# A change to a kernel

A Trainium2 kernel in raw Bass. Each change is traced through the code before it is run; then its result is given, and at the end why.

## The inputs

From the reference program:

~~~python
D_MODEL = 1024
BATCH = 1
SEQ = 1024
DEPTH = 1
DEC_BATCH = 1
DEC_SEQ = 64
PAST_LEN = 1024
CHUNK = 64
WINDOW = 128
WINDOW_CHUNKS = WINDOW // CHUNK
HEAD_DIM = 64
ATTN_HEADS = 8
KV_HEADS = 2
ATTN_GROUP = ATTN_HEADS // KV_HEADS
RET_HEADS = 8
RET_HEAD_DIM = 64
ATTN_WIDTH = ATTN_HEADS * HEAD_DIM
KV_WIDTH = KV_HEADS * HEAD_DIM
RET_WIDTH = RET_HEADS * RET_HEAD_DIM
MIX_WIDTH = ATTN_WIDTH + RET_WIDTH
IN_WIDTH = ATTN_WIDTH + 2 * KV_WIDTH + 4 * RET_WIDTH
PEER_HEADS = 8
PEER_KEYS = 128
PEER_EXPERTS = PEER_KEYS * PEER_KEYS
PEER_QDIM = 256
PEER_HALF = PEER_QDIM // 2
PEER_TOPK = 16
PEER_BLOCK = 128
EPS = 1e-6
NEG_INF = -1e30
kernel_name = "hymba_swa_retention_peer_stream_step"
_drawn_inputs = setup_inputs
def setup_inputs(seed: int = 0) -> dict:
    key = jax.random.key(seed)
    ks = jax.random.split(key, 18)
    f32 = jnp.float32
    nrm = lambda k, shape, scale: jax.random.normal(k, shape, f32) * scale
    return {
        "x_prompt": nrm(ks[0], (BATCH, SEQ, D_MODEL), 1.0),
        "x_sample": nrm(ks[1], (DEC_BATCH, DEC_SEQ, D_MODEL), 1.0),
        "cache_attn_k": nrm(ks[2], (DEPTH, DEC_BATCH, WINDOW, KV_HEADS, HEAD_DIM), 1.0),
        "cache_attn_v": nrm(ks[3], (DEPTH, DEC_BATCH, WINDOW, KV_HEADS, HEAD_DIM), 1.0),
        "state_ret": nrm(ks[4], (DEPTH, DEC_BATCH, RET_HEADS, RET_HEAD_DIM, RET_HEAD_DIM), 1.0),
        "attn_norm_g": 1.0 + nrm(ks[5], (DEPTH, D_MODEL), 0.01),
        "w_in": nrm(ks[6], (DEPTH, D_MODEL, IN_WIDTH), D_MODEL ** -0.5),
        "attn_sinks": nrm(ks[7], (DEPTH, ATTN_HEADS), 0.5),
        "ret_norm_g": 1.0 + nrm(ks[8], (DEPTH, RET_WIDTH), 0.01),
        "w_out": nrm(ks[9], (DEPTH, MIX_WIDTH, D_MODEL), MIX_WIDTH ** -0.5),
        "ffn_norm_g": 1.0 + nrm(ks[10], (DEPTH, D_MODEL), 0.01),
        "peer_w_q": nrm(ks[11], (DEPTH, D_MODEL, PEER_HEADS * PEER_QDIM), D_MODEL ** -0.5),
        "peer_sub_keys": nrm(ks[12], (DEPTH, PEER_HEADS, 2, PEER_KEYS, PEER_HALF), PEER_HALF ** -0.5),
        "peer_u": nrm(ks[13], (DEPTH, PEER_EXPERTS, D_MODEL), D_MODEL ** -0.5),
        "peer_v": nrm(ks[14], (DEPTH, PEER_EXPERTS, D_MODEL), 0.5),
        "final_norm_g": 1.0 + nrm(ks[15], (D_MODEL,), 0.01),
    }
def setup_inputs(seed=0):
    import zlib
    import numpy as np
    out = dict(_drawn_inputs(seed))
    spreads = {}
    factors = {'attn_sinks': 77.236, 'ret_norm_g': 55.908, 'final_norm_g': 187.697, 'ffn_norm_g': 20.294}
    for name, (base, spread) in spreads.items():
        noise = np.random.default_rng([zlib.crc32(name.encode()), seed]).standard_normal(out[name].shape)
        drawn = base * np.exp(spread * noise) if base else spread * noise
        out[name] = __import__('jax').numpy.asarray(drawn.astype(out[name].dtype))
    for name, factor in factors.items():
        out[name] = (out[name] * factor).astype(out[name].dtype)
    return out
~~~

## The kernel

This version passes the check below. Parts that the changes do not touch are left out, as marked.

~~~python
from contextlib import ExitStack
import numpy as np
import concourse.bass as bass
from concourse import mybir
ALU = mybir.AluOpType
ACT = mybir.ActivationFunctionType
F32 = mybir.dt.float32
I32 = mybir.dt.int32
U32 = mybir.dt.uint32
AX_X = mybir.AxisListType.X
P = 128
D = 1024
KC = D // P
CHUNK = 64
WINDOW = 128
HD = 64
HEADS = 8
KVH = 2
RH = 8
AW = HEADS * HD
KVW = KVH * HD
RW = RH * HD
IN_W = AW + 2 * KVW + 4 * RW
C_KA, C_VA = AW, AW + KVW
C_QR = AW + 2 * KVW
C_KR, C_VR, C_GT = C_QR + RW, C_QR + 2 * RW, C_QR + 3 * RW
PH = 8
NKEY = 128
TOPK = 16
HC = 2 * PH
EPS = 1e-6
SLOTS = PH * TOPK
PROMPT_BLOCKS = 8
NBLK = PROMPT_BLOCKS + 1
SAMPLE = PROMPT_BLOCKS
MASKED_DIST = 1e30 * 256
WCOLS = 512
N_IN, N_OUT, N_Q = -(-IN_W // WCOLS), D // WCOLS, 2 * PH * 128 // WCOLS
WRING = 3
EARLY = 4
# ... lines 41 to 43 left out
WTBUF = 2
WORK = 6144
RING = 14
# ... lines 47 to 54 left out
W_PIECES = pieces()
# ... lines 56 to 61 left out
SLOPES = [2.0 ** (-8.0 * (h + 1) / HEADS) for h in range(HEADS)]
# ... lines 63 to 73 left out
PHASES = [
# ... lines 75 to 86 left out
PIECE = 16
# ... lines 88 to 94 left out
class Planner:
# ... lines 96 to 126 left out
    def phase(self, us, vs, split, share):
# ... lines 128 to 131 left out
        begun = self.count
# ... lines 133 to 144 left out
    for blocks, us, vs in PHASES:
# ... lines 146 to 159 left out
class Pace:
    NORM, PIECE, ATTN, PEER = 6, 7.2, 55, 105
    BEGUN_PEER = (58, 103)
    SPARE = 6
    def __init__(self, blocks, items):
        g = len(blocks)
        begun = blocks == PHASES[1][0]
# ... lines 167 to 183 left out
        self.begun = begun
# ... lines 185 to 190 left out
def shape_constants():
# ... lines 192 to 197 left out
    scale = HD ** -0.5
# ... lines 199 to 201 left out
    gin = np.zeros((P, RH // 2, P))
    gout = np.zeros((P, 2, RH))
    gblk = np.zeros((P, 2, RH // 2))
    for h in range(RH):
        g = np.exp(lg[h])
        decay[:, h % 2, h // 2] = np.where(seen, g ** np.abs(i - j), 0.0) * scale
        half = slice(HD * (h % 2), HD * (h % 2) + HD)
# ... lines 209 to 218 left out
def hymba_peer_program(nc, x_prompt, x_sample, cache_attn_k, cache_attn_v, state_ret, attn_norm_g, w_in,
# ... lines 220 to 225 left out
    def w_piece(n):
        name, p, half = W_PIECES[n]
# ... lines 228 to 235 left out
    with ExitStack() as ctx:
# ... lines 237 to 243 left out
        dist, ident, iota16 = cv[0], cv[6], cv[5]
        decay = cv[1].rearrange("p (e a i) -> p e a i", e=2, a=RH // 2)
        gin = cv[2].rearrange("p (a i) -> p a i", i=P)
        gout = cv[3].rearrange("p (s h) -> p s h", s=2)
# ... lines 248 to 251 left out
        g_ret = sb("g_ret", [P, RW])
        sinks = sb("sinks", [P, HEADS])
        wbuf = sb("wbuf", [P, WRING, KC // 2 * WCOLS])
        keysT = sb("keysT", [P, HC, NKEY])
        ring = sb("ring", [P, RING, D])
        x_in = sb("x_in", [P, 2, D])
        h_nat = sb("h_nat", [P, D])
# ... lines 259 to 264 left out
        early = ring[:, 2:5, :].rearrange("p r n -> p (r n)")
        x_of = {0: ring[:, 0, :]}
        act_of = {0: ring[:, 1, :].rearrange("p (k t) -> p k t", t=P)}
        proj_of, pq_of = {0: early[:, 0:IN_W]}, {0: early[:, 0:HC * P]}
        for blocks, _, _ in PHASES[1:]:
            for g, b in enumerate(blocks):
                x_of[b], act_of[b] = x_in[:, g, :], actT[:, g]
                proj_of[b] = wide[:, g * IN_W:(g + 1) * IN_W]
# ... lines 273 to 279 left out
        KW = WINDOW + P
        scores = part(HEADS * KW).rearrange("p (h k) -> p h k", h=HEADS)
        qT = part(AW).rearrange("p (j q) -> p j q", q=P)
        qrT = part(RW).rearrange("p (a q) -> p a q", q=P)
        krT = part(RW).rearrange("p (a q) -> p a q", q=P)
        qrTs = part(RW).rearrange("p (a q) -> p a q", q=P)
        k_dec = part(RW)
        gate_e = part(RW)
        retP = part(RH * P).rearrange("p (e a i) -> p e a i", e=2, a=RH // 2)
        off[0] = HEADS * KW
        probsT = part(HEADS * KW).rearrange("p (h s q) -> p h s q", h=HEADS, s=2)
# ... lines 291 to 296 stand in the diff
        top_f = part(HC * TOPK).rearrange("p (c k) -> p c k", k=TOPK)
        pos_f = part(2 * SLOTS).rearrange("p (s n) -> p s n", s=2)
        half_f = part(2 * SLOTS).rearrange("p (s n) -> p s n", s=2)
        expert_f = part(SLOTS)
        top_v = part(HC * TOPK).rearrange("p (c k) -> p c k", k=TOPK)
        best_v = part(PH * TOPK).rearrange("p (h k) -> p h k", k=TOPK)
        top_i = part(HC * TOPK).bitcast(U32).rearrange("p (c k) -> p c k", k=TOPK)
# ... lines 304 to 309 left out
        cache_kT = sb("cache_kT", [P, WINDOW])
        kT_win = sb("kT_win", [P, WINDOW + P])
        v_prev = sb("v_prev", [P, KVW])
        cache_k = sb("cache_k", [P, KVW])
        cache_v = sb("cache_v", [P, KVW])
        state = sb("state", [P, RH // 2, 2 * HD])
        state_s = sb("state_s", [P, RH // 2, HD])
        state_p = sb("state_p", [P, RH // 2, HD])
        stats = sb("stats", [P, 8, HEADS])
        row_max, neg_max, sink_e, den, rden, r_sum, r_var, r_std = (stats[:, i, :] for i in range(8))
# ... lines 320 to 323 left out
        u_gate = sb("u_gate", [P, UBUF, SLOTS])
        hidden = sb("hidden", [P, SLOTS])
        weight = sb("weight", [P, SLOTS])
        weightT = sb("weightT", [P, WTBUF, P])
        spread = sb("spread", [P, 2 * PIECE * 32 + 31])
        x1_v = sb("x1_v", [P, D])
# ... lines 330 to 335 stand in the diff
        keys_in = sem("keys_in")
        x_landed = [sem(f"x_landed{g}") for g in range(3)]
        w_landed = [sem(f"w_landed{i}") for i in range(WRING)]
        x1_stored = [sem(f"x1_stored{g}") for g in range(3)]
        sample_packed = sem("sample_packed")
        x1_in = sem("x1_in")
# ... lines 342 to 345 left out
        vec_step = sem("vec_step")
        act_step = sem("act_step")
        cleared = sem("cleared")
# ... lines 349 to 351 left out
        kv_carried = sem("kv_carried")
# ... lines 353 to 355 left out
        in_done, proj_ready = sem("in_done"), sem("proj_ready")
        qk_tr, qk_ready = sem("qk_tr"), sem("qk_ready")
        scores_done, scores_read = sem("scores_done"), sem("scores_read")
        max_ready, exp_ready, gate_exp = sem("max_ready"), sem("exp_ready"), sem("gate_exp")
        ret_done, retP_ready = sem("ret_done"), sem("retP_ready")
        or_done, kv_done, or_read = sem("or_done"), sem("kv_done"), sem("or_read")
        state_ready = sem("state_ready")
        var_ready, sd_ready = sem("var_ready"), sem("sd_ready")
        probs_tr, probsT_ready = sem("probs_tr"), sem("probsT_ready")
        ctx_done, mixed_ready = sem("ctx_done"), sem("mixed_ready")
        mix_tr, mixT_ready = sem("mix_tr"), sem("mixT_ready")
# ... lines 367 to 397 left out
        class Chain:
            def __init__(self, eng, own):
                self.eng, self.own, self.count, self.last = eng, own, {}, None
            def put(self, ins, signal=None):
                signal = signal or self.own
                ins.then_inc(signal, 1)
                self.count[signal.name] = self.count.get(signal.name, 0) + 1
                self.last = (signal, self.count[signal.name])
            def settle(self):
                self.eng.wait_ge(*self.last)
# ... lines 408 to 420 left out
        def _(sp):
            def load_piece(blocks, n):
# ... lines 423 to 425 left out
                elif n >= WRING:
                    name, p, half = W_PIECES[n - WRING]
                    if half == 0:
                        firsts = sum(h == 0 for _, _, h in W_PIECES[:n - WRING + 1])
                        grp = next(i for i, phase in enumerate(PHASES) if phase[0] == blocks)
                        sp.wait_ge(half_used, grp * (N_IN - 1 + N_OUT + N_Q) + firsts)
                    elif name == "w_in":
                        sp.wait_ge(in_done, N_IN * b0 + (p + 1) * G)
# ... lines 434 to 458 left out
            def store_window_and_state(b):
                T = rows(b)
                sp.wait_ge(proj_ready, N_IN * NBLK)
                for c, old, dst_p, dst_s in ((C_KA, cache_k, new_k_prompt, new_k_sample),
                                             (C_VA, cache_v, new_v_prompt, new_v_sample)):
                    dst = (dst_s if b == SAMPLE else dst_p)[0, 0].rearrange("t h d -> t (h d)")
                    sp.dma_start(dst[WINDOW - T:WINDOW, :], proj_of[b][0:T, c:c + KVW]).then_inc(side_stored, 16)
                    if b == SAMPLE:
                        sp.wait_ge(cache_in, 64)
                        sp.dma_start(dst[0:WINDOW - T, :], old[T:WINDOW, :]).then_inc(side_stored, 16)
                sp.wait_ge(state_ready, b + 1)
                dst = (new_s_sample if b == SAMPLE else new_s_prompt)[0, 0].rearrange("(a e) d f -> e d a f", e=2)
                for e in range(2):
                    half = slice(HD * e, HD * e + HD)
                    src = state[half, :, half] if b == SAMPLE else state_p[half, :, :]
                    sp.dma_start(dst[e], src).then_inc(side_stored, 16)
            th = Threader(nothing)
            for n_phase, (blocks, _, _) in enumerate(PHASES):
# ... lines 477 to 483 left out
                if b0 == 0:
                    load_x(0)
                    sp.dma_start(const[:], tables).then_inc(consts_in, 16)
                    for t, src in ((g_attn, attn_norm_g[0]), (g_ffn, ffn_norm_g[0]), (g_ret, ret_norm_g[0]),
                                   (sinks, attn_sinks[0]), (g_fin, final_norm_g)):
                        sp.dma_start(t[:], src.partition_broadcast(P)).then_inc(consts_in, 16)
# ... lines 490 to 494 left out
                    for e in range(2):
                        half = slice(HD * e, HD * e + HD)
                        sp.dma_start(state_s[half, :, :], old[e]).then_inc(cache_in, 16)
# ... lines 498 to 524 left out
        def _(pool):
            pool.memset(spread[:], 0.0).then_inc(cleared, 1)
            pool.memset(weight[:], 0.0).then_inc(cleared, 1)
            pool.memset(state[:, :, :], 0.0).then_inc(cleared, 1)
# ... lines 529 to 558 left out
        def _(act):
            ch = Chain(act, act_step)
            copy = nc.scalar.copy
# ... lines 562 to 586 left out
            def spread_out(v, piece):
# ... lines 588 to 592 left out
                else:
                    act.wait_ge(cleared, 3)
                at = n % 2 * PIECE * 32
                dst = spread[:, at:at + PIECE * 32].rearrange("p (r j c) -> p r j c", j=groups, c=32)[:, :, :, 31]
                if v != SAMPLE:
                    src = weightT[:, v % WTBUF, :].rearrange("p (j r) -> p r j", j=groups)[:, piece * runs:(piece + 1) * runs, :]
                    ch.put(copy(dst, src), spread_ready)
                else:
                    for half in (slice(0, 64), slice(64, 128)):
                        src = weightT[half, v % WTBUF, half].rearrange("p (j r) -> p r j", j=groups)
                        src = src[:, piece * runs:(piece + 1) * runs, :]
# ... lines 604 to 611 left out
            def square_sum(b, g, ms, sd, sq):
# ... lines 613 to 615 left out
                ch.put(nc.scalar.activation(junk[0:T, :], x_of[b][0:T, :], ACT.Square,
                                            accum_out=norm_s[0:T, g:g + 1]), sq)
                act.wait_ge(ms, b + 1)
                ch.put(nc.scalar.activation(norm_s[0:T, 4 + g:5 + g], norm_s[0:T, 2 + g:3 + g], ACT.Sqrt), sd)
            def four(bank, T):
                return ps[:, bank, :].rearrange("p (c t) -> p c t", c=4)[:, :, 0:T]
            def squares_1(blocks):
                for g, b in enumerate(blocks):
                    th.step("norm1", g)
                    act.wait_ge(x_landed[place(b)], 16 * len(sharing(b)))
                    if b == 0:
                        act.wait_ge(cleared, 3)
                    square_sum(b, g, ms1_ready, sd1_ready, sq1_ready)
            def h_copied(g, b):
                T = rows(b)
                th.step("norm1", g, 0.5)
                for i in range(2):
                    act.wait_ge(h_tr, 2 * b + i + 1)
                    ch.put(copy(act_of[b][:, 4 * i:4 * i + 4, 0:T], four(i, T)), hT_ready)
            def projected(blocks, chunks):
                G = len(blocks)
                for p in chunks:
                    for g, b in enumerate(blocks):
                        m = p * G + g
                        th.step("w_in", p * G, (G + g + 1) / 2)
                        act.wait_ge(in_done, N_IN * blocks[0] + m + 1)
                        T = rows(b)
                        end = min((p + 1) * WCOLS, IN_W)
                        dst, src = proj_of[b][0:T, p * WCOLS:end], ps[0:T, 2 + m % 2, 0:end - p * WCOLS]
                        if p == 0:
                            for v in range(KVH):
                                heads = proj_of[b][0:T, 0:AW].rearrange("p (j v d) -> p j v d", v=KVH, d=HD)[:, :, v, :]
                                part_v = src[:, v * AW // KVH:(v + 1) * AW // KVH].rearrange("p (j d) -> p j d", d=HD)
                                ch.put(copy(heads, part_v), proj_ready if v else None)
                        else:
                            ch.put(copy(dst, src), proj_ready)
            th = Threader(item)
            for n_phase, (blocks, _, _) in enumerate(PHASES):
                th.phase(n_phase)
                G = len(blocks)
                if not G:
                    th.rest()
                    continue
                b0 = blocks[0]
                begun = blocks == following
                if not begun:
                    squares_1(blocks)
                if b0 == 0:
                    for i in range(4):
                        act.wait_ge(keys_tr, i + 1)
                        ch.put(copy(keysT[:, 4 * i:4 * i + 4, :], four(i, P)), keys_ready)
                    act.wait_ge(cache_tr, 1)
                    ch.put(copy(cache_kT[:], ps[:, 0, 0:P]), keys_ready)
# ... lines 669 to 684 stand in the diff
                    act.wait_ge(qk_tr, 4 * b + 4)
                    ch.put(copy(krT[:, :, 0:T], four(3, T)), qk_ready)
                    ch.put(nc.scalar.activation(gate_e[0:T, :], proj_of[b][0:T, C_GT:C_GT + RW], ACT.Exp, scale=-1.0),
                           gate_exp)
                    th.step("attn", g, 0.25)
                    act.wait_ge(max_ready, b + 1)
                    for h in range(HEADS):
                        ch.put(nc.scalar.activation(scores[0:T, h, lo:hi], scores[0:T, h, lo:hi], ACT.Exp,
                                                    bias=neg_max[0:T, h:h + 1], accum_out=den[0:T, h:h + 1]))
                    ch.put(nc.scalar.activation(sink_e[0:T, :], sink_e[0:T, :], ACT.Exp), exp_ready)
                    th.step("attn", g, 0.55)
                    act.wait_ge(var_ready, b + 1)
# ... lines 697 to 708 stand in the diff
                            ch.put(copy(dst, src), probsT_ready)
                    th.step("attn", g, 0.8)
                    if b < SAMPLE:
                        act.wait_ge(ctx_done, b + 1)
                        ch.settle()
                        cached = b + 1 == SAMPLE
                        if cached:
                            act.wait_ge(cache_in, 64)
                        ch.put(copy(kT_win[:, 0:WINDOW], cache_kT[:] if cached else kT_win[:, WINDOW:WINDOW + T]))
                        ch.put(copy(v_prev[:], cache_v[:] if cached else proj_of[b][:, C_VA:C_VA + KVW]), kv_carried)
                    th.step("attn", g, 0.9)
                    for i in range(2):
                        act.wait_ge(mix_tr, 2 * b + i + 1)
                        ch.put(copy(act_of[b][:, 4 * i:4 * i + 4, 0:T], four(i, T)), mixT_ready)
# ... lines 723 to 726 left out
                for g, b in enumerate(blocks):
                    T = rows(b)
                    th.step("norm2", g, 0.5)
                    for i in range(2):
                        act.wait_ge(h2_tr, 2 * b + i + 1)
                        ch.put(copy(act_of[b][:, 4 * i:4 * i + 4, 0:T], four(i, T)), h2T_ready)
                if b0 == 0:
                    squares_1(following)
                if blocks[-1] == SAMPLE:
                    act.wait_ge(side_stored, 16 * 10)
                def query_copied(b, i, bank):
                    T = rows(b)
                    act.wait_ge(pq_tr, N_Q * b + i + 1)
                    ch.put(copy(pqT[:, 4 * i:4 * i + 4, 0:T], four(bank, T)), pqT_ready)
                def sims_copied(b, i, bank):
                    T = rows(b)
                    act.wait_ge(sims_done, N_Q * b + i + 1)
                    ch.put(copy(sims[0:T, 4 * i:4 * i + 4, :], four(bank, P)[0:T]), sims_ready)
                def weighed(b):
                    act.wait_ge(gdiff_ready, b + 1)
                    bv = best_v[0:rows(b), :, :]
                    ch.put(nc.scalar.activation(bv, bv, ACT.Exp), gexp_ready)
# ... lines 749 to 789 left out
        def _(dve):
# ... lines 791 to 808 left out
            def weights(u):
# ... lines 810 to 812 left out
                dve.wait_ge(cleared, 3)
# ... lines 814 to 824 left out
            def final(v):
# ... lines 826 to 831 left out
                ch.put(v_.tensor_tensor_reduce(out=acc, in0=x1_v[0:T, :], in1=x1_v[0:T, :], scale=1.0,
                                               scalar=0.0, op0=ALU.mult, op1=ALU.add,
                                               accum_out=fin_s[0:T, 0:1]), acc_read)
# ... lines 835 to 841 left out
            def norm(b, g, sq, ms, sd, gain, out, out_sem):
# ... lines 843 to 849 left out
                def last():
                    ch.put(v_.scalar_tensor_tensor(out=out[0:T, :], in0=x_of[b][0:T, :],
                                                   scalar=norm_s[0:T, 6 + g:7 + g], in1=gain[0:T, :],
                                                   op0=ALU.mult, op1=ALU.mult), out_sem)
                return last
            def norm_1(blocks):
                for g, b in enumerate(blocks):
                    th.step("norm1", g)
                    last = norm(b, g, sq1_ready, ms1_ready, sd1_ready, g_attn, h_nat, h_ready)
                    if b:
                        dve.wait_ge(h_tr, 2 * b)
                        dve.wait_ge(mix_tr, 2 * blocks[0])
                    last()
            def per_head(ap, T, n):
                return ap[0:T, :].unsqueeze(2).broadcast_to([T, HEADS, n])
            def top16(values, best, where, T, count, tick, arrival=nothing):
                for half in range(2):
                    out = slice(8 * half, 8 * half + 8)
                    ch.settle()
                    for c in range(count):
                        if half == 0:
# ... lines 871 to 873 left out
                    ch.settle()
# ... lines 875 to 877 left out
                    if half == 0:
                        ch.settle()
# ... lines 880 to 884 left out
            for n_phase, (blocks, _, _) in enumerate(PHASES):
                th.phase(n_phase)
                G = len(blocks)
                if not G:
                    th.rest()
                    continue
                b0 = blocks[0]
                if blocks != following:
                    norm_1(blocks)
                for g, b in enumerate(blocks):
# ... lines 895 to 913 stand in the diff
                    ch.settle()
                    ch.put(v_.tensor_tensor(row_max[0:T, :], row_max[0:T, :], sinks[0:T, :], ALU.max))
# ... lines 916 to 921 stand in the diff
                        src = ps[0:T, e, :].rearrange("p (a i) -> p a i", i=P)[:, :, 0:T]
# ... lines 923 to 929 stand in the diff
                    ch.settle()
                    ch.put(v_.tensor_scalar(r_sum[0:T, :], r_sum[0:T, :], 1.0 / HD, None, ALU.mult))
                    ch.settle()
                    ch.put(v_.tensor_tensor(cen, o_ps, per_head(r_sum, T, HD), ALU.subtract), or_read)
                    ch.settle()
                    ch.put(v_.tensor_tensor(sq, cen, cen, ALU.mult))
                    ch.settle()
                    ch.put(v_.tensor_reduce(r_var[0:T, :], sq, AX_X, ALU.add))
                    ch.settle()
                    ch.put(v_.tensor_scalar(r_var[0:T, :], r_var[0:T, :], 1.0 / HD, EPS, ALU.mult, ALU.add), var_ready)
                    dve.wait_ge(kv_done, b + 1)
                    for e in range(2):
                        half = slice(HD * e, HD * e + HD)
                        ch.put(v_.tensor_tensor(
                            state[half, :, half], state[half, :, half],
                            gblk[half, 1 if b == SAMPLE else 0, :].unsqueeze(2).broadcast_to([HD, RH // 2, HD]),
                            ALU.mult))
                    ch.settle()
# ... lines 948 to 954 stand in the diff
                    if last_prompt:
                        dve.wait_ge(cache_in, 64)
                        ch.settle()
                        for e in range(2):
                            half = slice(HD * e, HD * e + HD)
                            ch.put(v_.tensor_copy(state[half, :, half], state_s[half, :, :]),
                                   state_ready if e else None)
                    th.step("attn", g, 0.7)
                    dve.wait_ge(gate_exp, b + 1)
                    ch.put(v_.tensor_scalar(gate_e[0:T, :], gate_e[0:T, :], 1.0, None, ALU.add))
                    ch.settle()
                    ch.put(v_.reciprocal(gate_e[0:T, :], gate_e[0:T, :]))
                    ch.settle()
                    ch.put(v_.tensor_tensor(gate_e[0:T, :], gate_e[0:T, :], proj_of[b][0:T, C_GT:C_GT + RW], ALU.mult))
                    dve.wait_ge(sd_ready, b + 1)
                    ch.put(v_.reciprocal(r_std[0:T, :], r_std[0:T, :]))
                    ch.settle()
                    ch.put(v_.tensor_tensor(gate_e[0:T, :], gate_e[0:T, :], g_ret[0:T, :], ALU.mult))
                    ch.put(v_.tensor_tensor(cen, cen, per_head(r_std, T, HD), ALU.mult))
                    ch.settle()
                    dve.wait_ge(h_tr, 2 * (b0 + G))
                    if g:
                        dve.wait_ge(mix_tr, 2 * b)
                    ch.put(v_.tensor_tensor(h_nat[0:T, AW:AW + RW], centred[0:T, :], gate_e[0:T, :], ALU.mult))
                    dve.wait_ge(exp_ready, b + 1)
                    ch.put(v_.tensor_tensor(den[0:T, :], den[0:T, :], sink_e[0:T, :], ALU.add))
                    ch.settle()
                    ch.put(v_.reciprocal(rden[0:T, :], den[0:T, :]))
                    ch.settle()
# ... lines 984 to 990 stand in the diff
                        m = p * G + g
                        th.step("w_out", p * G, (G + g + 1) / 2)
                        T = rows(b)
                        dve.wait_ge(out_done, N_OUT * b0 + m + 1)
                        x = x_of[b][0:T, p * WCOLS:(p + 1) * WCOLS]
                        ch.put(v_.tensor_tensor(x, x, ps[0:T, 2 + m % 2, 0:WCOLS], ALU.add), x1_ready)
# ... lines 997 to 1005 left out
                for g, b in enumerate(blocks):
# ... lines 1007 to 1016 left out
                    def experts_turned(b):
# ... lines 1018 to 1020 left out
                        ch.put(v_.tensor_copy(v_idx[:, b % VBUF, 0:rows(b)], ps[:, 0, 0:rows(b)]), expertT_ready)
# ... lines 1022 to 1024 left out
                    for h0, h1 in ((0, PH // 2), (PH // 2, PH)) if b == 0 else ((0, PH),):
# ... lines 1026 to 1028 left out
                        ch.settle()
# ... lines 1030 to 1086 left out
        def _(pe):
            def item(kind, b, k):
                if kind == "v" and k % QUAD == QUAD - 1:
                    quad(b, k // QUAD)
                elif kind == "weights":
                    pe.wait_ge(weight_ready, b + 1)
                    pe.transpose(ps[:, B_UX, 0:P], weight[:], ident).then_inc(weight_tr, 1)
            def quad(v, q):
# ... lines 1095 to 1100 left out
                for c in range(2):
                    for i, (t, tile) in enumerate(zip(tokens, tiles)):
                        j = 32 * (t // 32)
                        at = 32 * ((QUAD * q + i) % (2 * PIECE)) + 31 - t % 32
                        mm = pe.matmul(ps[j:j + 32, B_ACC + c, :], spread[:, at:at + 32],
                                       tile[:, 512 * c:512 * c + 512], start=(t % 32 == 0),
                                       stop=(t % 32 == 31), skip_group_check=True)
                mm.then_inc(summed, 1)
            def transposed(bank, T, src, count, signal, width=P):
                for c in range(count):
                    mm = pe.transpose(ps[0:width, bank, c * P:c * P + T], src(c), ident[0:T, 0:T])
                mm.then_inc(signal, 1)
# ... lines 1113 to 1121 left out
            def project(blocks, grp, chunks):
                G = len(blocks)
                def free(g, b, m):
                    pe.wait_ge(hT_ready, 2 * b + 2)
                    if m >= 2:
                        pe.wait_ge(proj_ready, N_IN * blocks[0] + m - 1)
                for p in chunks:
                    products(grp, "w_in", p, blocks, free, in_done)
            def products(grp, name, p, blocks, free, signal):
                G = len(blocks)
                parts = halves(name, p)
                for i, (n, half) in enumerate(parts):
                    last = i == len(parts) - 1
                    for g, b in enumerate(blocks):
# ... lines 1136 to 1139 left out
                        pe.wait_ge(w_landed[n % WRING],
                                   16 * (grp * len(range(n % WRING, PIECES, WRING)) + n // WRING + 1))
                        w = w_place(n)
                        ks = range(KC) if half is None else range(half * (KC // 2), (half + 1) * (KC // 2))
                        for k in ks:
                            if k == ks[len(ks) // 2]:
                                th.step(name, p * G, (i * G + g + 0.5) / len(parts))
                            mm = pe.matmul(ps[0:T, 2 + m % 2, 0:w.shape[-1]], act_of[b][:, k, 0:T], w[:, k - ks[0], :],
                                           start=(k == 0), stop=(k == KC - 1), skip_group_check=True)
                        if last:
                            mm.then_inc(signal, 1)
                        elif g == G - 1:
                            mm.then_inc(half_used, 1)
            th = Threader(item)
            pe.wait_ge(consts_in, 16 * 6)
            grp = 0
            for n_phase, (blocks, _, _) in enumerate(PHASES):
                th.phase(n_phase)
                G = len(blocks)
                if not G:
                    th.rest()
                    continue
# ... lines 1162 to 1166 left out
                    pe.wait_ge(cache_in, 64)
                    pe.wait_ge(keys_ready, 1)
                    transposed(0, P, lambda c: cache_k[:], 1, cache_tr)
                    pe.wait_ge(keys_ready, 5)
                begun = blocks == following
                if b0:
                    pe.wait_ge(expertT_ready, b0)
# ... lines 1174 to 1183 stand in the diff
                    if g:
                        pe.wait_ge(mixT_ready, 2 * b)
                    transposed(0, T, lambda c: pr[0:T, c * P:(c + 1) * P], 4, qk_tr)
                    transposed(1, T, lambda c: pr[0:T, C_KA:C_KA + KVW], 1, qk_tr)
                    transposed(2, T, lambda c: pr[0:T, C_QR + c * P:C_QR + (c + 1) * P], 4, qk_tr)
# ... lines 1189 to 1196 stand in the diff
                        mm = pe.matmul(ps[0:T, h // 2, c + lo:c + hi], qT[half, h % 4, 0:T], kT_win[half, lo:hi],
                                       start=True, stop=True)
                        if h % 2:
                            mm.then_inc(scores_done, 1)
                    th.step("attn", g, 0.3)
                    for e in range(2):
                        pe.wait_ge(scores_read, 4 * b + e + 1)
                        half = slice(HD * e, HD * e + HD)
                        for a in range(RH // 2):
                            mm = pe.matmul(ps[0:T, e, a * P:a * P + T], krT[half, a, 0:T], qrT[half, a, 0:T],
                                           start=True, stop=True)
                        mm.then_inc(ret_done, 1)
# ... lines 1209 to 1218 stand in the diff
                        for e in range(2):
                            h = 2 * a + e
                            mm = pe.matmul(ps[0:T, 2, h * HD:(h + 1) * HD], retP[0:T, e, a, 0:T],
                                           pr[0:T, C_VR + h * HD:C_VR + (h + 1) * HD], start=False, stop=(e == 1),
                                           skip_group_check=True)
                    mm.then_inc(or_done, 1)
                    for a in range(RH // 2):
                        mm = pe.matmul(ps[:, 3, a * P:(a + 1) * P], k_dec[0:T, a * P:(a + 1) * P],
                                       pr[0:T, C_VR + a * P:C_VR + (a + 1) * P], start=True, stop=True)
                    mm.then_inc(kv_done, 1)
                    th.step("attn", g, 0.6)
                    pe.wait_ge(exp_ready, b + 1)
                    for i in range(4):
                        if i == 2:
                            pe.wait_ge(or_read, b + 1)
                        if i == 3:
                            pe.wait_ge(state_ready, b + 1)
# ... lines 1236 to 1258 stand in the diff
                    for i in range(2):
                        transposed(i, T, lambda c: h_nat[0:T, (4 * i + c) * P:(4 * i + c + 1) * P], 4, mix_tr)
                def out_free(g, b, m):
                    pe.wait_ge(mixT_ready, 2 * b + 2)
                    if m >= 2:
                        pe.wait_ge(x1_ready, N_OUT * b0 + m - 1)
                for p in range(N_OUT):
                    products(grp, "w_out", p, blocks, out_free, out_done)
                for g, b in enumerate(blocks):
# ... lines 1268 to 1270 left out
                    pe.wait_ge(mixT_ready, 2 * (b0 + G))
# ... lines 1272 to 1283 left out
                def similarities(b, i, bank):
                    for c in range(4 * i, 4 * i + 4):
                        mm = pe.matmul(ps[0:rows(b), bank, (c % 4) * P:(c % 4 + 1) * P], pqT[:, c, 0:rows(b)],
                                       keysT[:, c, :], start=True, stop=True)
                    mm.then_inc(sims_done, 1)
# ... lines 1289 to 1297 left out
                for p in range(N_Q):
                    products(grp, "w_q", p, blocks, q_free, q_done)
# ... lines 1300 to 1361 left out
~~~

## The check

Each version is built for the chip and then run in the instruction-level simulator with its race detector on. The run must end, and the outputs must be finite and agree with the reference within bounds. A version can fail by a data race, a semaphore race, a deadlock, NaN or inf, wrong values, a read of memory that it has not written, or a refusal by the build. The simulator fills memory that was never written with NaN and refuses most reads of bytes that still belong to an earlier tile.

## Change 1, to the kernel above

~~~diff
--- before.py
+++ after.py
@@ -291,6 +291,7 @@
         off[0] += 2 * RW
         centred = part(RW)
         squares = part(RW)
+        probsT_0 = ring[:, 8, :].rearrange("p (h q) -> p h q", h=HEADS)
         off[0] = 0
         pqT = part(HC * P).rearrange("p (c t) -> p c t", t=P)
         sims = part(HC * NKEY).rearrange("p (c n) -> p c n", n=NKEY)
@@ -330,6 +331,7 @@
         fin_s = sb("fin_s", [P, 4])
         ps = ctx.enter_context(nc.psum_tensor("ps", [P, 8, 512], F32))
         B_UX, B_ACC = 4, 6
+        B0_SCORES, B0_A, B0_B = 4, 6, 7
         ux_ps = ps[:, B_UX:B_UX + 2, :].rearrange("p a n -> p (a n)")
         consts_in = sem("consts_in")
         cache_in = sem("cache_in")
@@ -669,16 +671,52 @@
                 if not begun:
                     for g, b in enumerate(blocks):
                         h_copied(g, b)
-                projected(blocks, range(EARLY if begun else 0, N_IN))
+                if b0 == 0:
+                    projected(blocks, range(2))
+                    act.wait_ge(qk_tr, 1)
+                    ch.put(nc.scalar.mul(qT[:, :, :], four(B0_A, P), HD ** -0.5), qk_ready)
+                    act.wait_ge(qk_tr, 2)
+                    ch.put(copy(kT_win[:, WINDOW:WINDOW + P], ps[:, B0_B, 0:P]), qk_ready)
+                    projected(blocks, range(2, 4))
+                    act.wait_ge(qk_tr, 3)
+                    ch.put(copy(qrT[:, :, :], four(B0_A, P)), qk_ready)
+                    act.wait_ge(qk_tr, 4)
+                    ch.put(copy(krT[:, :, :], four(B0_B, P)), qk_ready)
+                    act.wait_ge(max_ready, 1)
+                    for h in range(HEADS):
+                        own = scores[:, h, WINDOW:WINDOW + P]
+                        ch.put(nc.scalar.activation(own, own, ACT.Exp, bias=neg_max[:, h:h + 1],
+                                                    accum_out=den[:, h:h + 1]))
+                    ch.put(nc.scalar.activation(sink_e[:, :], sink_e[:, :], ACT.Exp), exp_ready)
+                    projected(blocks, range(4, 5))
+                    for i in range(2):
+                        act.wait_ge(probs_tr, i + 1)
+                        ch.put(copy(probsT_0[:, 4 * i:4 * i + 4, :], four(B0_SCORES + i, P)), probsT_ready)
+                    projected(blocks, range(5, N_IN))
+                    ch.settle()
+                    ch.put(nc.scalar.activation(gate_e[:, :], proj_of[0][:, C_GT:C_GT + RW], ACT.Exp, scale=-1.0),
+                           gate_exp)
+                    act.wait_ge(var_ready, 1)
+                    ch.put(nc.scalar.activation(r_std[:, :], r_var[:, :], ACT.Sqrt), sd_ready)
+                    act.wait_ge(ctx_done, 1)
+                    ch.settle()
+                    ch.put(copy(kT_win[:, 0:WINDOW], kT_win[:, WINDOW:WINDOW + P]))
+                    ch.put(copy(v_prev[:], proj_of[0][:, C_VA:C_VA + KVW]), kv_carried)
+                    for i in range(2):
+                        act.wait_ge(mix_tr, i + 1)
+                        ch.put(copy(act_of[0][:, 4 * i:4 * i + 4, :], four(i, P)), mixT_ready)
+                else:
+                    projected(blocks, range(EARLY if begun else 0, N_IN))
                 for g, b in enumerate(blocks):
+                    if b == 0:
+                        continue
                     T = rows(b)
-                    lo, hi = (WINDOW if b == 0 else 0), WINDOW + T
+                    lo, hi = 0, WINDOW + T
                     th.step("attn", g, 0.05)
                     act.wait_ge(qk_tr, 4 * b + 1)
                     ch.put(nc.scalar.mul(qT[:, :, 0:T], four(0, T), HD ** -0.5), qk_ready)
                     act.wait_ge(qk_tr, 4 * b + 2)
-                    if b:
-                        ch.settle()
+                    ch.settle()
                     ch.put(copy(kT_win[:, WINDOW:WINDOW + T], ps[:, 1, 0:T]), qk_ready)
                     act.wait_ge(qk_tr, 4 * b + 3)
                     ch.put(copy(qrT[:, :, 0:T], four(2, T)), qk_ready)
@@ -697,12 +735,10 @@
                     ch.put(nc.scalar.activation(r_std[0:T, :], r_var[0:T, :], ACT.Sqrt), sd_ready)
                     th.step("attn", g, 0.65)
                     for i in range(4):
-                        act.wait_ge(probs_tr, 4 * b + i + 1)
+                        act.wait_ge(probs_tr, 4 * b + i - 1)
                         src = ps[:, i, :].rearrange("p (h s q) -> p h s q", h=2, s=2)
                         dst = probsT[:, 2 * i:2 * i + 2, :, :]
-                        if b == 0:
-                            ch.put(copy(dst[:, :, 1, :], src[:, :, 1, :]), probsT_ready)
-                        elif b == SAMPLE:
+                        if b == SAMPLE:
                             ch.put(copy(dst[:, :, 0, 0:T], src[:, :, 0, 0:T]))
                             ch.put(copy(dst[0:T, :, 1, 0:T], src[0:T, :, 1, 0:T]), probsT_ready)
                         else:
@@ -895,19 +931,24 @@
                     T = rows(b)
                     lo, hi = (WINDOW if b == 0 else 0), WINDOW + T
                     th.step("attn", g, 0.1)
-                    dve.wait_ge(proj_ready, N_IN * b0 + (N_IN - 1) * G + g + 1)
-                    ch.put(v_.tensor_tensor(k_dec[0:T, :].rearrange("p (h d) -> p h d", h=RH),
-                                            proj_of[b][0:T, C_KR:C_KR + RW].rearrange("p (h d) -> p h d", h=RH),
-                                            per_head(gout[:, 1 if b == SAMPLE else 0, :], T, HD), ALU.mult))
-                    dve.wait_ge(qk_ready, 4 * b + 4)
-                    ch.put(v_.tensor_tensor(qrTs[:, :, 0:T], qrT[:, :, 0:T], gin[:, :, 0:T], ALU.mult))
+                    def key_sides():
+                        dve.wait_ge(proj_ready, 4 if b == 0 else N_IN * b0 + (N_IN - 1) * G + g + 1)
+                        ch.put(v_.tensor_tensor(k_dec[0:T, :].rearrange("p (h d) -> p h d", h=RH),
+                                                proj_of[b][0:T, C_KR:C_KR + RW].rearrange("p (h d) -> p h d", h=RH),
+                                                per_head(gout[:, 1 if b == SAMPLE else 0, :], T, HD), ALU.mult))
+                        dve.wait_ge(qk_ready, 4 * b + 4)
+                        ch.put(v_.tensor_tensor(qrTs[:, :, 0:T], qrT[:, :, 0:T], gin[:, :, 0:T], ALU.mult))
+                    if b:
+                        key_sides()
                     th.step("attn", g, 0.2)
                     for h in range(HEADS):
                         if h % 2 == 0:
                             dve.wait_ge(scores_done, 4 * b + h // 2 + 1)
                         c = (h % 2) * KW
+                        src = (ps[0:T, h // 2, c:c + hi] if b else
+                               ps[:, B0_SCORES + h // 4, (h % 4) * P:(h % 4 + 1) * P])
                         ch.put(v_.scalar_tensor_tensor(out=scores[0:T, h, lo:hi], in0=dist[0:T, lo:hi],
-                                                       scalar=-SLOPES[h], in1=ps[0:T, h // 2, c + lo:c + hi],
+                                                       scalar=-SLOPES[h], in1=src,
                                                        op0=ALU.mult, op1=ALU.add), scores_read if h % 2 else None)
                     ch.settle()
                     ch.put(v_.tensor_reduce(row_max[0:T, :], scores[0:T, :, lo:hi], AX_X, ALU.max))
@@ -916,6 +957,8 @@
                     ch.settle()
                     ch.put(v_.tensor_tensor(sink_e[0:T, :], sinks[0:T, :], row_max[0:T, :], ALU.subtract))
                     ch.put(v_.tensor_scalar(neg_max[0:T, :], row_max[0:T, :], -1.0, None, ALU.mult), max_ready)
+                    if b == 0:
+                        key_sides()
                     th.step("attn", g, 0.35)
                     for e in range(2):
                         dve.wait_ge(ret_done, 2 * b + e + 1)
@@ -923,7 +966,7 @@
                         ch.put(v_.tensor_tensor(retP[0:T, e, :, 0:T], src, decay[0:T, e, :, 0:T], ALU.mult), retP_ready)
                     th.step("attn", g, 0.5)
                     dve.wait_ge(or_done, b + 1)
-                    o_ps = ps[0:T, 2, :].rearrange("p (h d) -> p h d", h=RH)
+                    o_ps = ps[0:T, 2 if b else B0_A, :].rearrange("p (h d) -> p h d", h=RH)
                     cen = centred[0:T, :].rearrange("p (h d) -> p h d", h=RH)
                     sq = squares[0:T, :].rearrange("p (h d) -> p h d", h=RH)
                     ch.put(v_.tensor_reduce(r_sum[0:T, :], o_ps, AX_X, ALU.add))
@@ -948,7 +991,7 @@
                     last_prompt = b + 1 == SAMPLE
                     for e in range(2):
                         half = slice(HD * e, HD * e + HD)
-                        kv = ps[half, 3, :].rearrange("p (a f) -> p a f", a=RH // 2)[:, :, half]
+                        kv = ps[half, 3 if b else B0_B, :].rearrange("p (a f) -> p a f", a=RH // 2)[:, :, half]
                         dst = state_p[half, :, :] if last_prompt else state[half, :, half]
                         ch.put(v_.tensor_tensor(dst, state[half, :, half], kv, ALU.add),
                                state_ready if e and not last_prompt else None)
@@ -984,7 +1027,7 @@
                     th.step("attn", g, 0.85)
                     dve.wait_ge(ctx_done, b + 1)
                     ch.put(v_.tensor_tensor(h_nat[0:T, 0:AW].rearrange("p (h d) -> p h d", h=HEADS),
-                                            ps[0:T, 3, :].rearrange("p (h d) -> p h d", h=HEADS),
+                                            ps[0:T, 3 if b else B0_SCORES, :].rearrange("p (h d) -> p h d", h=HEADS),
                                             per_head(rden, T, HD), ALU.mult), mixed_ready)
                 for p in range(N_OUT):
                     for g, b in enumerate(blocks):
@@ -1174,10 +1217,74 @@
                 if not begun:
                     for g, b in enumerate(blocks):
                         h_transposed(g, b, sims_ready, 4 * b0)
-                project(blocks, grp, range(EARLY if begun else 0, N_IN))
+                if b0 == 0:
+                    pr = proj_of[0]
+                    project(blocks, grp, range(2))
+                    pe.wait_ge(proj_ready, 1)
+                    transposed(B0_A, P, lambda c: pr[:, c * P:(c + 1) * P], 4, qk_tr)
+                    pe.wait_ge(proj_ready, 2)
+                    transposed(B0_B, P, lambda c: pr[:, C_KA:C_KA + KVW], 1, qk_tr)
+                    project(blocks, grp, range(2, 3))
+                    pe.wait_ge(qk_ready, 2)
+                    for h in range(HEADS):
+                        half = slice(HD * (h // 4), HD * (h // 4) + HD)
+                        mm = pe.matmul(ps[:, B0_SCORES + h // 4, (h % 4) * P:(h % 4 + 1) * P], qT[half, h % 4, :],
+                                       kT_win[half, WINDOW:WINDOW + P], start=True, stop=True)
+                        if h % 2:
+                            mm.then_inc(scores_done, 1)
+                    project(blocks, grp, range(3, 4))
+                    pe.wait_ge(proj_ready, 3)
+                    transposed(B0_A, P, lambda c: pr[:, C_QR + c * P:C_QR + (c + 1) * P], 4, qk_tr)
+                    pe.wait_ge(proj_ready, 4)
+                    transposed(B0_B, P, lambda c: pr[:, C_KR + c * P:C_KR + (c + 1) * P], 4, qk_tr)
+                    project(blocks, grp, range(4, 5))
+                    pe.wait_ge(qk_ready, 4)
+                    for e in range(2):
+                        half = slice(HD * e, HD * e + HD)
+                        for a in range(RH // 2):
+                            mm = pe.matmul(ps[:, e, a * P:(a + 1) * P], krT[half, a, :], qrT[half, a, :],
+                                           start=True, stop=True)
+                        mm.then_inc(ret_done, 1)
+                    pe.wait_ge(scores_read, 4)
+                    pe.wait_ge(exp_ready, 1)
+                    for i in range(2):
+                        for h in range(4 * i, 4 * i + 4):
+                            mm = pe.transpose(ps[:, B0_SCORES + i, (h % 4) * P:(h % 4 + 1) * P],
+                                              scores[:, h, WINDOW:WINDOW + P], ident)
+                        mm.then_inc(probs_tr, 1)
+                    project(blocks, grp, range(5, N_IN))
+                    pe.wait_ge(proj_ready, 5)
+                    pe.wait_ge(retP_ready, 2)
+                    pe.wait_ge(cleared, 3)
+                    for a in range(RH // 2):
+                        pe.matmul(ps[:, B0_A, a * P:(a + 1) * P], qrTs[:, a, :], state[:, a, :],
+                                  start=True, stop=False, skip_group_check=True)
+                        for e in range(2):
+                            h = 2 * a + e
+                            mm = pe.matmul(ps[:, B0_A, h * HD:(h + 1) * HD], retP[:, e, a, :],
+                                           pr[:, C_VR + h * HD:C_VR + (h + 1) * HD], start=False, stop=(e == 1),
+                                           skip_group_check=True)
+                    mm.then_inc(or_done, 1)
+                    for a in range(RH // 2):
+                        mm = pe.matmul(ps[:, B0_B, a * P:(a + 1) * P], k_dec[:, a * P:(a + 1) * P],
+                                       pr[:, C_VR + a * P:C_VR + (a + 1) * P], start=True, stop=True)
+                    mm.then_inc(kv_done, 1)
+                    pe.wait_ge(probsT_ready, 2)
+                    for h in range(HEADS):
+                        v0 = HD * (h // 4)
+                        mm = pe.matmul(ps[:, B0_SCORES, h * HD:(h + 1) * HD], probsT_0[:, h, :],
+                                       pr[:, C_VA + v0:C_VA + v0 + HD], start=True, stop=True)
+                    mm.then_inc(ctx_done, 1)
+                    pe.wait_ge(mixed_ready, 1)
+                    for i in range(2):
+                        transposed(i, P, lambda c: h_nat[:, (4 * i + c) * P:(4 * i + c + 1) * P], 4, mix_tr)
+                else:
+                    project(blocks, grp, range(EARLY if begun else 0, N_IN))
                 for g, b in enumerate(blocks):
+                    if b == 0:
+                        continue
                     T = rows(b)
-                    lo, hi = (WINDOW if b == 0 else 0), WINDOW + T
+                    lo, hi = 0, WINDOW + T
                     pr = proj_of[b]
                     th.step("attn", g)
                     pe.wait_ge(proj_ready, N_IN * (b0 + G))
@@ -1189,8 +1296,7 @@
                     transposed(3, T, lambda c: pr[0:T, C_KR + c * P:C_KR + (c + 1) * P], 4, qk_tr)
                     th.step("attn", g, 0.15)
                     pe.wait_ge(qk_ready, 4 * b + 4)
-                    if b:
-                        pe.wait_ge(kv_carried, b)
+                    pe.wait_ge(kv_carried, b)
                     for h in range(HEADS):
                         half = slice(HD * (h // 4), HD * (h // 4) + HD)
                         c = (h % 2) * KW
@@ -1209,10 +1315,7 @@
                     th.step("attn", g, 0.45)
                     pe.wait_ge(scores_read, 4 * b + 4)
                     pe.wait_ge(retP_ready, 2 * b + 2)
-                    if b:
-                        pe.wait_ge(state_ready, b)
-                    else:
-                        pe.wait_ge(cleared, 3)
+                    pe.wait_ge(state_ready, b)
                     for a in range(RH // 2):
                         pe.matmul(ps[0:T, 2, a * P:(a + 1) * P], qrTs[:, a, 0:T], state[:, a, :],
                                   start=True, stop=False, skip_group_check=True)
@@ -1236,23 +1339,19 @@
                         for h in (2 * i, 2 * i + 1):
                             for s in range(2):
                                 keys = T if s else WINDOW
-                                if b == 0 and s == 0:
-                                    continue
                                 c = (2 * (h % 2) + s) * P
                                 mm = pe.transpose(ps[0:keys, i, c:c + T], scores[0:T, h, s * WINDOW:s * WINDOW + keys],
                                                   ident[0:T, 0:T])
                         mm.then_inc(probs_tr, 1)
                     th.step("attn", g, 0.75)
-                    pe.wait_ge(probsT_ready, 4 * b + 4)
-                    if b:
-                        pe.wait_ge(mixed_ready, b)
+                    pe.wait_ge(probsT_ready, 4 * b + 2)
+                    pe.wait_ge(mixed_ready, b)
                     for h in range(HEADS):
                         v0 = HD * (h // 4)
                         out = ps[0:T, 3, h * HD:(h + 1) * HD]
-                        if b:
-                            pe.matmul(out, probsT[:, h, 0, 0:T], v_prev[:, v0:v0 + HD], start=True, stop=False)
+                        pe.matmul(out, probsT[:, h, 0, 0:T], v_prev[:, v0:v0 + HD], start=True, stop=False)
                         mm = pe.matmul(out, probsT[0:T, h, 1, 0:T], pr[0:T, C_VA + v0:C_VA + v0 + HD],
-                                       start=(b == 0), stop=True)
+                                       start=False, stop=True)
                     mm.then_inc(ctx_done, 1)
                     th.step("attn", g, 0.9)
                     pe.wait_ge(mixed_ready, b + 1)
~~~

### Trace

**Step 1, the hunks in order.**
- 291: `probsT_0` is a view of `ring[:, 8, :]`, [P, 8, 128].
- 331: names PSUM banks `B0_SCORES` = 4 (and 5), `B0_A` = 6, `B0_B` = 7.
- 669 (ACT): block 0 gets its own sequence between `projected` pieces. It touches qT, kT_win, qrT, krT, scores, probsT_0, gate_e, kv_carried and mixT_ready. The loop skips b == 0.
- 697: the probs_tr wait becomes `4 * b + i - 1`.
- 895 (DVE): `key_sides()` moves after max_ready for b == 0; its scores source becomes `ps[:, 4 + h // 4, (h % 4) * P ...]`.
- 916, 923, 948, 984: the call to `key_sides`; o_ps comes from bank 6, kv from bank 7, ctx from bank 4 for b == 0.
- 1174 (PE): block 0 is interleaved with `project`; the rest lose their b == 0 branches. probsT_ready becomes `4 * b + 2`.

**Step 2, is each projection slice present before it is read?** IN_W = 512 + 256 + 2048 = 2816, so N_IN = 6. The columns are q 0–511, KA 512–639, VA 640–767, QR 768–1279, KR 1280–1791, VR 1792–2303, GT 2304–2815. The q transposes wait for proj_ready 1 (piece 0), KA for 2, QR (pieces 1 and 2) for 3, KR (pieces 2 and 3) for 4. VR needs pieces 3 and 4, and `pe.wait_ge(proj_ready, 5)` covers them. On DVE, k_dec waits for 4, which covers KR. On ACT, GT is read after `projected(blocks, range(5, N_IN))` and `ch.settle()`. All slices are covered.

**Step 3, is there a cycle between PE, ACT and DVE?** PE piece m waits for proj_ready m − 1: piece 2 for 1, 3 for 2, 4 for 3, 5 for 4. ACT copies pieces 0 and 1, then waits for qk_tr 1 and 2, which PE issues before piece 2. PE scores wait for qk_ready 2, already given. ACT then copies pieces 2 and 3, takes qk_tr 3 and 4, and waits for max_ready; DVE reaches that from scores_done 4 alone, since `key_sides` was moved after it. PE piece 4 and ret need proj_ready 3 and qk_ready 4, both issued before ACT's wait. exp_ready 1 follows max_ready, then probs_tr, piece 4's copy, probsT_ready 2, and piece 5. DVE needs ret_done 2, or_done, kv_done, gate_exp, sd_ready and ctx_done, and each has its producer earlier in the other queues. No cycle appears.

**Step 4, the counts for later blocks.** Block 0 now raises probs_tr and probsT_ready by 2 instead of 4. For b = 1, i = 0 the wait is 4 + 0 − 1 = 3 = 2 + 1; for i = 3 it is 6. For b = 8, i = 3 it is 34 = 2 + 32. probsT_ready for b = 1 is 6 = 2 + 4. scores_done and scores_read still give 4, qk_tr 4, qk_ready 4, ret_done 2. The counts agree.

**Step 5, who owns ring slot 8?** Block 0 occupies slots 0 to 4. ACT writes probsT_0, and PE reads it after `pe.wait_ge(probsT_ready, 2)`. The Pool queue's gathers are in left-out lines, but expert indices of block 0 exist only after DVE has passed `dve.wait_ge(ctx_done, b + 1)`, so a gather keyed by them comes after the PE reads. Any other left-out use of slot 8 cannot be judged. Keeping away from probsT is needed: probsT begins at HEADS*KW = 2048 and spans qT, qrT, krT and qrTs, and qrTs is still live then.

**Step 6, reuse of banks 6, 7, 0 and 1.** Bank 6 takes q transposes, then QR after qk_ready 2 (the q copy finished), then the retention output after qk_ready 4. Bank 7 takes KA, KR, then kv, under the same waits. Banks 0 and 1 held the h transposes; `pe.wait_ge(hT_ready, 2 * b + 2)` inside `free` releases them before ret. DVE reads bank e after ret_done e + 1, and each increment closes a whole bank. The mix transposes follow mixed_ready 1. These hold at bank level.

**Step 7, banks 4 and 5 while the scores are written.** PE runs, with one wait before the loop:
`mm = pe.matmul(ps[:, B0_SCORES + h // 4, (h % 4) * P:(h % 4 + 1) * P], ...)` and `if h % 2: mm.then_inc(scores_done, 1)`.
Heads 0–3 go to bank 4, heads 4–7 to bank 5. Increments come after h = 1, 3, 5, 7.
DVE has `if h % 2 == 0: dve.wait_ge(scores_done, 4 * b + h // 2 + 1)`.
At h = 0 it waits for 1, which is met once head 1 has completed. It then reads bank 4, columns 0–127, on all 128 partitions.
Does anything hold PE's heads 2 and 3, bank 4 columns 256–511, until DVE is done? PE's only wait before them is `pe.wait_ge(qk_ready, 2)`; `scores_read` is waited on only later, before the probability transposes. Does anything hold DVE until head 3 has completed? The wait for h = 0 asks only for 1; 2 is asked at h = 2.
So DVE's reads of heads 0 and 1 and PE's writes of heads 2 and 3 are unordered in one bank on all four quadrants. The same recurs in bank 5: h = 4 waits for 3 while heads 6 and 7 are written.
The old layout used bank `h // 2`, two heads per bank, so that same wait closed a full bank. Packing four heads per bank kept the wait and lost that.

**Step 8, does sharing a bank at disjoint columns matter?** The Trainium skill's PSUM page says that a TensorE write and a VectorE access in the same bank and quadrant at once raise a collision, disjoint columns included, and that guarding must be per bank × quadrant rather than per address. The bytes differ, so this is a bank conflict, not an overlap of bytes. The two streams also meet in time: as soon as head 1 signals, DVE starts while PE goes straight on.

**Step 9, the remaining reads of banks 4 and 5.** The probability transposes wait for scores_read 4 and exp_ready 1, after all DVE reads. Each increments once per bank, after four heads, and ACT copies on i + 1. The context matmul into bank 4 follows probsT_ready 2, and DVE reads it after ctx_done. All of these are guarded by bank.

**Step 10, forecast.** Data placement, counts and progress close. One fault stands: DVE's score reads share bank 4, then bank 5, with PE's still-running score matmuls, with no wait on either side. It comes early in block 0 and no schedule-independent order removes it. The residual doubt is whether the detector counts accesses at disjoint columns. The expected first failure is a PSUM bank conflict, reported as a data race.

Verdict before the run: it fails with a data race (chance of passing: 12 in 100).

### Result

The version failed with a data race.

~~~text
PsumBankConflict: PSUM bank conflict (core 0): DVE READ(ps) and the earlier PE WRITE(ps) both use PSUM bank 4, partitions 0-31, and nothing orders them: the earlier instruction is PE instruction #58 and engine DVE is only synchronized with PE instructions through #56.
Prior Instruction I-15045 :  PE Matmult out=[dt.float32@ps_set+2432:[[4096, 128], [1, 128]]] in=[dt.float32@kT_win_set+128:[[256, 64], [1, 128]], dt.float32@work_set+2432:[[6144, 64], [1, 128]]] start_tensor_calc=True stop_tensor_calc=True tile_size=(64, 128) tile_position=(0, 0)  update:S[scores_done]++1
Current Instruction I-10293 : DVE TensorScalarPtr wait:S[scores_done]>=1 out=[dt.float32@work_set+128:[[6144, 128], [1, 128]]] in=[dt.float32@const_set+128:[[1960, 128], [1, 128]], -0.5, dt.float32@ps_set+2048:[[4096, 128], [1, 128]]] op0=AluOpType.mult reverse0=False op1=AluOpType.add reverse1=False apply_transpose=False is_tensor_scalar_addr=False is_scalar_tensor_tensor=True is_tensor_tensor_scan=False negate_second_output=False  update:S[vec_step]++1
~~~

## Trying a fix

Step 7 found this fault: DVE's head 0 read (ps_set+2048, scores_done>=1) is synchronized through PE #56, head 1, while PE #58 writes head 3 at ps_set+2432, also bank 4. Block 0 needs count 2 before bank 4 and 4 before bank 5; later blocks keep their counts.

~~~diff
--- before.py
+++ after.py
@@ -944,5 +944,5 @@
                     for h in range(HEADS):
                         if h % 2 == 0:
-                            dve.wait_ge(scores_done, 4 * b + h // 2 + 1)
+                            dve.wait_ge(scores_done, 4 * b + (h // 2 + 1 if b else 2 * (h // 4) + 2))
                         c = (h % 2) * KW
                         src = (ps[0:T, h // 2, c:c + hi] if b else
~~~

For block 0 the waits become 2, 2, 4, 4, so heads 0 to 3 finish in bank 4 before its first read, and heads 4 to 7 in bank 5 likewise. PE issues all eight score matmuls after qk_ready 2 without waiting for scores_read, so no cycle or changed total arises. The other block 0 banks are already handed over whole. The remaining risk is a fault that this one hid, likely around ring slot 8 or left-out lines. Chance of passing: 84 in 100.

The patched version passed the check.

The pass confirms that the waits 2 and 4 order block 0's score reads by whole bank; the patched version was not run on a chip. The patch cures the fault. It gives up letting DVE read heads 0 and 1 while PE writes heads 2 and 3, and likewise in bank 5; reads of bank 4 may still overlap writes to bank 5. The doubt stated before this run, about ring slot 8 and left-out lines, was a guess, and no failure came from there.

## Why change 1 failed

The Trainium skill's PSUM page has TensorE and VectorE kept apart by bank × quadrant: a write against a read there gives a `PSUM_COLLISION` error and mostly wrong read data, disjoint columns included. On a chip a run can go wrong this way whenever the two accesses overlap in time. Before the change, `ps[0:T, h // 2, c + lo:c + hi]` held two heads per bank, so one increment of `scores_done` closed a whole bank.

The trace in hindsight. The forecast was right. Step 7 decided it and step 8 supplied the bank × quadrant rule; the message bears both out.

Step 3 misorders ACT: "then probs_tr, piece 4's copy". In the code `projected(blocks, range(4, 5))` stands before `act.wait_ge(probs_tr, i + 1)`. The absence of a cycle still holds.

Step 5 rested partly on left-out Pool lines for ring slot 8; the patched version shows no failure there in the simulator. Step 10's doubt about disjoint columns is settled: the checker objected at columns 0–127 against 384–511. The second conflict, in bank 5, was not reported, but the printed waits leave it open in the same way; the patched version's value 4 covers it.

To carry over. When a layout change puts more matmul outputs into one PSUM bank, recount each reader's wait: it must cover the last write to that bank in the 32-partition quadrants being read, not merely the slice being read, unless the later writes are held back until the read is done.
